# A change to a kernel

A Trainium2 kernel in raw Bass. Each change is traced through the code before it is run; then its result is given, and at the end why.

## The inputs

From the reference program:

~~~python
D_MODEL = 1024
BATCH = 1
SEQ = 512
DEPTH = 4
N_MIXERS = 3
N_A_LAYERS = (DEPTH + 2) // 3
N_B_LAYERS = (DEPTH + 1) // 3
N_C_LAYERS = DEPTH // 3
NORM_EPS = 1e-6
NEG_BIG = -1e30
LB_FLOOR = 1e-30
A_WIDTH = D_MODEL
A_HEAD_DIM = 128
A_HEADS = A_WIDTH // A_HEAD_DIM
A_CHUNK = 64
B_HEAD_DIM = 64
B_HEADS = D_MODEL // B_HEAD_DIM
B_WIDTH = B_HEADS * B_HEAD_DIM
DILATED_GROUPS = ((128, 1), (512, 4), (2048, 16))
B_N_GROUPS = len(DILATED_GROUPS)
ALIBI_MAX_EXP = 8.0
C_WIDTH = D_MODEL
C_CHUNK = 128
C_GROUPS = 8
C_GROUP_DIM = C_WIDTH // C_GROUPS
kernel_name = 'hybrid_hgrn2_dilated_gmlp'
_drawn_inputs = setup_inputs
def setup_inputs(seed: int = 0) -> dict:
    key = jax.random.key(seed)
    ks = jax.random.split(key, 16)
    nrm = jax.random.normal
    f32 = jnp.float32
    return {
        'x': nrm(ks[0], (BATCH, SEQ, D_MODEL), f32),
        'norm_w': 1.0 + 0.02 * nrm(ks[1], (DEPTH, D_MODEL), f32),
        'a_w_in': nrm(ks[2], (N_A_LAYERS, D_MODEL, 4 * A_WIDTH), f32) * D_MODEL ** -0.5,
        'a_lower_bounds': 0.1 * nrm(ks[3], (N_A_LAYERS, A_WIDTH), f32),
        'a_o_norm_w': 1.0 + 0.02 * nrm(ks[4], (N_A_LAYERS, A_HEAD_DIM), f32),
        'a_w_out': nrm(ks[5], (N_A_LAYERS, A_WIDTH, D_MODEL), f32) * A_WIDTH ** -0.5,
        'b_w_in': nrm(ks[6], (N_B_LAYERS, D_MODEL, (3 * B_N_GROUPS + 1) * B_WIDTH), f32) * D_MODEL ** -0.5,
        'b_q_norm_w': 1.0 + 0.02 * nrm(ks[7], (N_B_LAYERS, B_N_GROUPS, B_HEAD_DIM), f32),
        'b_k_norm_w': 1.0 + 0.02 * nrm(ks[8], (N_B_LAYERS, B_N_GROUPS, B_HEAD_DIM), f32),
        'b_w_out': nrm(ks[9], (N_B_LAYERS, B_WIDTH, D_MODEL), f32) * B_WIDTH ** -0.5,
        'c_w_in': nrm(ks[10], (N_C_LAYERS, D_MODEL, 3 * C_WIDTH), f32) * D_MODEL ** -0.5,
        'c_v_norm_w': 1.0 + 0.02 * nrm(ks[11], (N_C_LAYERS, C_WIDTH), f32),
        'c_v_norm_b': 0.02 * nrm(ks[12], (N_C_LAYERS, C_WIDTH), f32),
        'c_w_s': nrm(ks[13], (N_C_LAYERS, C_GROUPS, C_CHUNK, C_CHUNK), f32) * C_CHUNK ** -0.5,
        'c_b_s': 1.0 + 0.1 * nrm(ks[14], (N_C_LAYERS, C_GROUPS, C_CHUNK), f32),
        'c_w_out': nrm(ks[15], (N_C_LAYERS, C_WIDTH, D_MODEL), f32) * C_WIDTH ** -0.5,
    }
def setup_inputs(seed=0):
    import zlib
    import numpy as np
    out = dict(_drawn_inputs(seed))
    spreads = {}
    factors = {'a_lower_bounds': 8.0,
     'a_o_norm_w': 3.845,
     'b_q_norm_w': 8.0,
     'b_k_norm_w': 8.0,
     'c_v_norm_w': 8.0,
     'c_v_norm_b': 8.0}
    for name, (base, spread) in spreads.items():
        noise = np.random.default_rng([zlib.crc32(name.encode()), seed]).standard_normal(out[name].shape)
        drawn = base * np.exp(spread * noise) if base else spread * noise
        out[name] = __import__('jax').numpy.asarray(drawn.astype(out[name].dtype))
    for name, factor in factors.items():
        out[name] = (out[name] * factor).astype(out[name].dtype)
    return out
~~~

## The kernel

This version passes the check below. Parts that the changes do not touch are left out, as marked.

~~~python
from contextlib import ExitStack
import numpy as np
import concourse.bass as bass
from concourse import mybir
F32 = mybir.dt.float32
F32R = mybir.dt.float32r
U8 = mybir.dt.uint8
ALU = mybir.AluOpType
ACT = mybir.ActivationFunctionType
AX = mybir.AxisListType.X
P = 128
D = 1024
S = 512
KT = D // P
TT = S // P
HEADS = D // P
# ... lines 17 to 22 left out
B_PARTS = (0, 1, 3, 4, 5, 6, 7, 8, 2, 9)
A_CHUNKS, B_CHUNKS, OUT_CHUNKS = len(A_PARTS), len(B_PARTS), 8
# ... lines 25 to 30 left out
C_V_CHUNKS, C_UG_CHUNKS = 8, 16
# ... lines 32 to 37 left out
B_UNITS = 12
B_BANKS = B_UNITS + 2
B_TURNS = 7
QK_TURNS = (0, 1, 3, 5, 7, 9, 11)
B_SLOTS = 4
SLOT_AT = (8, 28, 44, 60, 76, 92)
# ... lines 44 to 46 left out
ACC_OF = (HEADS * A_CHUNKS, HEADS * B_BANKS, 4 * TT + C_UG_CHUNKS, HEADS * A_CHUNKS)
# ... lines 48 to 62 left out
    last = C_V_CHUNKS + C_UG_CHUNKS - 2
    return pair_ring(c) if c < last else (2, 5)[c - last]
def shape_constants():
    ident = np.eye(P, dtype=np.float32)
# ... lines 67 to 76 left out
        at = P * TT + n * 64 * TT
        masks[:, at:at + 64 * TT] = np.tile(own.astype(np.uint8), (1, TT))
    i, j = np.arange(P)[:, None], np.arange(P)[None, :]
    before = np.where(j >= i, j - i - P, MASKED)
# ... lines 81 to 89 left out
def build(nc, x, norm_w, a_w_in, a_lower_bounds, a_o_norm_w, a_w_out, b_w_in, b_q_norm_w, b_k_norm_w,
# ... lines 91 to 95 left out
    def sem(name):
        return ctx.enter_context(nc.semaphore(name))
    with ctx:
# ... lines 99 to 107 left out
        ident = sb("ident", [P, P])
# ... lines 109 to 115 left out
        def carve(start, *shape):
            n = int(np.prod(shape))
            assert start + n <= 17008
            v = scratch[:, start:start + n]
            if len(shape) == 2:
                v = v.rearrange("p (a b) -> p a b", a=shape[0])
            if len(shape) == 3:
                v = v.rearrange("p (a b c) -> p a b c", a=shape[0], b=shape[1])
            return v, start + n
        at = 0
        a_q, at = carve(at, 2, S)
        a_k, at = carve(at, 2, S)
        a_t, at = carve(at, 2, 2 * S)
        a_v, at = carve(at, 2, S)
        a_gate, at = carve(at, 2, S)
        a_sig, at = carve(at, 3, S)
        a_vt, at = carve(at, TT, P)
        a_sd, at = carve(at, TT, P)
        a_kt, at = carve(at, 3, P)
        a_st, at = carve(at, 3, P)
        a_sq, at = carve(at, TT, P)
        a_on, at = carve(at, TT, P)
        a_ss, at = carve(at, 3, TT)
        a_qk, at = carve(at, S + S // 2)
# ... lines 140 to 142 left out
        at = 0
        b_raw, at = carve(at, B_UNITS, 256)
        b_qk, at = carve(at, 6, S)
        b_v, at = carve(at, 2, 2 * TT, P)
        b_v0, at = carve(at, TT, P)
        b_vf, at = carve(at, S)
        b_g, at = carve(at, 2, S)
        b_sg, at = carve(at, S)
# ... lines 151 to 157 stand in the diff
        b_d = b_lse[:, 0]
        b_ss, at = carve(at, B_UNITS * 4)
        b_rs, at = carve(at, B_UNITS * 4)
        b_m, at = carve(at, 4 * B_SLOTS)
        b_l, at = carve(at, 4 * B_SLOTS)
        b_rl, at = carve(at, 4 * B_SLOTS)
        b_lnl, at = carve(at, 4 * B_SLOTS)
        slope = sb("slope", [P, 48])
        at = 0
        c_v, at = carve(at, TT, D)
        c_base, at = carve(at, HEADS, P)
        c_ones, at = carve(at, P)
        c_ws, at = carve(at, HEADS, P)
        c_wt, at = carve(at, HEADS, P)
        c_bs, at = carve(at, HEADS, P)
        c_sp, at = carve(at, S)
        c_x2, at = carve(at, 2, S)
        c_z, at = carve(at, 2, S)
        c_u, at = carve(at, 2, S)
        c_g, at = carve(at, 2, S)
        c_st, at = carve(at, TT, 12)
        c_mv, at = carve(at, TT, 4)
        causal, at = carve(at, P)
        ps = [ctx.enter_context(nc.psum_tensor(f"ps{n}", [P, S], F32)) for n in range(8)]
        acc = ps[0:2]
        score = ps[2:4]
        turn = ps[4:6]
# ... lines 185 to 190 left out
        s_x = [sem(f"s_x{t}") for t in range(TT)]
        s_normw = sem("s_normw")
# ... lines 193 to 198 stand in the diff
        vec_step = sem("vec_step")
        rstd_done = sem("rstd_done")
# ... lines 201 to 214 left out
        acc_ready = sem("acc_ready")
# ... lines 216 to 252 left out
        s_biased = sem("s_biased")
        m_done = sem("m_done")
        e_done = sem("e_done")
        pT_ready = sem("pT_ready")
# ... lines 257 to 259 left out
        vf_done = sem("vf_done")
# ... lines 261 to 275 left out
        bgate_done = sem("bgate_done")
# ... lines 277 to 306 left out
        def static(v):
            return isinstance(v, int)
        def iterations(eng, body, peeled=0):
            body(0, 0, True, False, False)
            body(0, 1, True, True, False)
            with eng.Fori(1, HEADS // 2 - peeled) as j:
                body(j, 0, True, True, True)
                body(j, 1, True, True, True)
            for j in range(HEADS // 2 - peeled, HEADS // 2):
                body(j, 0, True, True, True)
                body(j, 1, True, True, True)
            body(HEADS // 2, 0, False, True, True)
            body(HEADS // 2, 1, False, False, True)
        def terms(a, b):
            return ((a[0], b[0]), (a[1], b[0]), (a[0], b[1]))
        def h_part(buf, n, t, half):
            ks = slice(half * 4, half * 4 + 4)
# ... lines 324 to 337 left out
        def keys_from(u):
            return P if u == 0 else 0
# ... lines 340 to 350 left out
        def _(sp):
# ... lines 352 to 362 left out
            def load_layer(n, w, parts):
                per = len(parts)
                def body(j, par, proj, mix, end):
# ... lines 366 to 380 left out
            for n in range(layers):
# ... lines 382 to 391 left out
                if n == 2:
# ... lines 393 to 395 left out
                    sp.dma_start(c_bs, c_b_s[0:1].to_broadcast([P, HEADS, P])).then_inc(s_cvec, 16)
# ... lines 397 to 405 left out
        def _(pool):
            pool.dma_start(ident[:], c_ident).then_inc(s_ident, 16)
# ... lines 408 to 418 left out
        def _(pe):
# ... lines 420 to 449 left out
            def wide(n, k, tiles):
                pe.wait_ge(y_lo, KT * n + k + 1)
                if k == 0:
                    pe.wait_ge(lo_done, OUT0[n] + 4)
                for t in tiles:
                    last = token_step(wide_bank(n, t)[:], None, k, t)
                    if k == KT - 1:
                        last.then_inc(out_ready, 1)
# ... lines 458 to 468 left out
            def lead_in(n):
# ... lines 470 to 484 left out
                if n == 0:
                    pe.wait_ge(h_lo, 6)
                    pe.wait_ge(s_const, 16 * SMALL_CONSTANTS)
                    nc.tensor.transpose(spare[:, 0:40], vec_rows[:], ident[0:40, 0:40]).then_inc(s_vecT, 1)
                if n != 2:
                    pe.wait_ge(h_lo, 8 * n + 8)
            def v_unit(n, p, t):
# ... lines 492 to 502 left out
                last.then_inc(acc_ready, 1)
            def layer_a(n, idx):
                H0 = HEADS * idx
                def body(j, par, proj, mix, end):
# ... lines 507 to 509 left out
                    later = not static(h) or h > H0
# ... lines 511 to 518 left out
                    def scores(g):
# ... lines 520 to 530 left out
                        if g < 2:
                            cols, to = (slice(0, S), bank[:]) if g == 0 else (slice(S, S + 256), bank[:, 0:256])
# ... lines 533 to 557 left out
                    def values():
                        pe.wait_ge(sd_done, h * 8 + 8)
                        pe.wait_ge(st_step, h * 3 + 3)
                        if later:
                            pe.wait_ge(on_done, h)
                        for t in range(TT):
                            to = obank[:, t * P:(t + 1) * P]
                            last = nc.tensor.matmul(to, a_sd[:, t], a_vt[:, t], start=True, stop=(t == 0))
                            if t:
                                last = nc.tensor.matmul(to, a_q[:, prev, t * P:(t + 1) * P], a_st[:, t - 1],
                                                        start=False, stop=True)
                        last.then_inc(o_ready, 1)
# ... lines 570 to 586 left out
                    steps = {}
# ... lines 588 to 604 left out
                    for ks in range(len(A_PARTS) * KT):
                        c, k = divmod(ks, KT)
                        if proj and static(i) and i == 0 and c < 2:
                            last = feature_step(acc[c][:, 256:S], a_ring(par, c), k, slice(256, S))
                            if k == KT - 1:
                                last.then_inc(acc_ready, 1)
                        elif proj:
# ... lines 612 to 615 left out
                            if k == KT - 1:
                                last.then_inc(acc_ready, 1)
                        for step in steps.get(ks, ()):
                            step()
                iterations(pe, body)
            def layer_b(n):
                def body(j, par, proj, mix, end):
                    i = j * 2 + par
# ... lines 624 to 630 stand in the diff
                        else:
                            pe.wait_ge(vf_done, h + 1)
                        if b >= 2:
                            pe.wait_ge(qkT_done, h * B_TURNS + (b - 1))
                        elif later:
                            pe.wait_ge((w_copied, w_diff)[b], h)
                        for t in range(TT):
                            of = b_raw[:, g * 4 + t, part * P:(part + 1) * P] if b < 6 else b_vf[:, t * P:(t + 1) * P]
                            last = nc.tensor.transpose(turn[b % 2][:, t * P:(t + 1) * P], of, ident[:])
                        last.then_inc(qkT_ready, 1)
                    def scores(w):
# ... lines 642 to 644 left out
                        if w or later:
                            pe.wait_ge(s_biased, h * B_SLOTS + w)
                        for k in range(2):
# ... lines 648 to 650 left out
                            for g in (1, 2) if stream else (0,):
                                for e in range(2):
                                    head = slice(e * 64, e * 64 + 64)
                                    if stream:
                                        to, keys = slice((g - 1) * P, g * P), tile
                                    else:
                                        to, keys = slice(keys_from(u), 2 * P), slice(max(t - 1, 0) * P, (t + 1) * P)
                                    last = nc.tensor.matmul(slot_half(score[e], k)[:, to], b_qk[head, 2 * g, tile],
# ... lines 659 to 661 left out
                    def turn_p(w):
                        pe.wait_ge(p_done, h * B_SLOTS + (w + 1))
                        for e in range(2):
                            if w == 0:
                                pe.wait_ge(qkT_done, h * B_TURNS + B_TURNS)
                            else:
# ... lines 668 to 674 stand in the diff
                        pe.wait_ge(pT_act, h * B_SLOTS + (w + 1))
                        pe.wait_ge(pT_dve, h * B_SLOTS + (w + 1))
                        if w % 2 == 0 and later:
# ... lines 678 to 680 left out
                        for at in range(keys_from(w), 4 * P, P):
# ... lines 682 to 690 left out
                    def turn_lse():
                        pe.wait_ge(lse_done, h + 1)
                        pe.wait_ge(pT_act, h * B_SLOTS + B_SLOTS)
                        pe.wait_ge(pT_dve, h * B_SLOTS + B_SLOTS)
                        for stream in range(2):
                            for t in range(TT):
                                tile = slice(t * P, (t + 1) * P)
                                last = nc.tensor.transpose(turn[stream][:, tile], b_lse[:, stream, tile], ident[:])
                            last.then_inc(lseT_ready, 1)
                    def bank_free(v):
                        if v >= 2:
                            pe.wait_ge(u_act, i * 12 + (v - 1))
# ... lines 703 to 728 stand in the diff
                            bank = acc[v % 2]
                            if k == 0:
# ... lines 731 to 736 left out
                            else:
                                g, t = divmod(v, TT)
                                half = b_half(par, g) * HALF
                                parts = 3 if g else 2
# ... lines 741 to 746 stand in the diff
            def layer_c(n):
                def turn_weights():
                    pe.wait_ge(cw_masked, 1)
                    pe.wait_ge(h_lo, 8 * n + 8)
                    for g in range(HEADS):
                        last = nc.tensor.transpose(turn[g // 4][:, g % 4 * P:(g % 4 + 1) * P], c_ws[:, g], ident[:])
                    last.then_inc(cwT_ready, 1)
                def weight_sums():
                    pe.wait_ge(cwT_done, 1)
                    pe.wait_ge(c_ones_done, 1)
                    for half in range(2):
                        last = nc.tensor.matmul(turn[half][:], c_ones, c_wt[:, half * 4:half * 4 + 4],
# ... lines 759 to 769 left out
                for p in range(LAYER_IN[n] // 2):
# ... lines 771 to 779 left out
                    for c in range(2):
# ... lines 781 to 789 left out
                        last.then_inc(acc_ready, 1)
# ... lines 791 to 810 left out
        def _(act):
# ... lines 812 to 821 left out
            def split_out(n, chunks):
                for c in chunks:
                    at = OUT0[n] + c
                    split_hi(at % RAW, 16 * (at // RAW + 1), OUT_RING[c], None)
# ... lines 826 to 829 left out
            def square(n, t):
# ... lines 831 to 839 left out
                nc.scalar.activation(stat[:, 4 + t:5 + t], stat[:, t:t + 1], ACT.Sqrt, scale=1.0 / D,
                                     bias=eps[:]).then_inc(root_done, 1)
# ... lines 842 to 873 left out
            def split_y(n, k):
                act.wait_ge(y_done, KT * n + k + 1)
                nc.scalar.activation(op_hi[:, k], y[:, k], ACT.Copy).then_inc(y_hi, 1)
# ... lines 877 to 881 left out
            def layer_a(n, idx):
                H0, A0, per = HEADS * idx, ACC0[n], len(A_PARTS)
                def body(j, par, proj, mix, end):
                    i = j * 2 + par
                    h = i + (H0 - 1)
                    later = not static(h) or h > H0
                    if mix:
                        act.wait_ge(acc_ready, i * 4 + A0)
# ... lines 890 to 903 left out
                    if proj:
# ... lines 905 to 907 left out
                        else:
                            act.wait_ge(acc_ready, i * 4 + A0)
                        split_chunks(IN0[n], per, j, par, (2, 3), a_ring)
                        act.wait_ge(acc_ready, i * 4 + (A0 + 1))
# ... lines 912 to 917 left out
                        act.wait_ge(acc_ready, i * 4 + (A0 + 2))
# ... lines 919 to 933 left out
                    if proj:
                        act.wait_ge(acc_ready, i * 4 + (A0 + 3))
# ... lines 936 to 938 left out
                    if mix:
# ... lines 940 to 945 left out
                        if not static(h) or h > 0:
                            act.wait_ge(rs_done, h)
                        nc.scalar.activation(a_ss[:, 1], a_ss[:, 0], ACT.Sqrt, scale=1.0 / P,
                                             bias=eps[:]).then_inc(oroot_done, 1)
                iterations(act, body)
            def layer_b(n):
                B0, per = ACC0[n], len(B_PARTS)
                def body(j, par, proj, mix, end):
                    i = j * 2 + par
# ... lines 955 to 961 stand in the diff
                        g, part = divmod(b, 2)
                        col = 18 + 3 * part + g
                        of, to = turn[b % 2][:], b_qk[:, b]
                        if g == 0:
                            of, to = by_residue(turn[b % 2]), by_token(to)
                        nc.scalar.activation(to, of, ACT.Copy, scale=vec[:, col:col + 1]).then_inc(qkT_done, 1)
                    def v_out():
                        act.wait_ge(qkT_ready, h * B_TURNS + B_TURNS)
                        if later:
# ... lines 971 to 984 stand in the diff
                        act.wait_ge(pT_ready, h * 8 + (2 * w + 1))
                        if w or later:
                            act.wait_ge(bo_ready, h * B_SLOTS + w)
                        first = keys_from(w)
                        nc.scalar.activation(b_pt[:, 0, first:], turn[0][:, first:], ACT.Copy).then_inc(pT_act, 1)
                    def log_sums():
                        act.wait_ge(e_done, h * 16 + 16)
                        if later:
                            act.wait_ge(lse_done, h)
                        nc.scalar.activation(b_lnl, b_l, ACT.Ln).then_inc(lnl_done, 1)
                    def weight_copy():
                        act.wait_ge(lseT_ready, h * 2 + 1)
                        if later:
                            act.wait_ge(mg_mul, h)
                        nc.scalar.activation(b_w, turn[0][:], ACT.Copy).then_inc(w_copied, 1)
                    def weight():
                        act.wait_ge(w_diff, h + 1)
                        nc.scalar.activation(b_w, b_w, ACT.Sigmoid, scale=-1.0).then_inc(w_sig, 1)
                    def dilated_out():
                        act.wait_ge(bo_ready, h * B_SLOTS + B_SLOTS)
                        if later:
                            act.wait_ge(mg_add, h)
                        nc.scalar.activation(by_token(b_t), by_residue(spare), ACT.Copy).then_inc(t_copied, 1)
                    def gate_sigmoid():
                        act.wait_ge(bgate_done, h + 1)
                        if later:
                            act.wait_ge(y_done, h + KT * n)
                        nc.scalar.activation(b_sg, b_g[:, prev], ACT.Sigmoid).then_inc(sg_done, 1)
                    def unit(u):
                        bank = acc[u % 2]
                        act.wait_ge(acc_ready, i * B_BANKS + (B0 + u + 1))
# ... lines 1016 to 1018 left out
                        if u == TT and not (static(i) and i < 2):
                            act.wait_ge(bo_ready, i * B_SLOTS - B_SLOTS)
# ... lines 1021 to 1023 left out
                    def group0_v():
                        act.wait_ge(acc_ready, i * B_BANKS + (B0 + B_UNITS + 1))
                        if mix:
                            act.wait_ge(qkT_ready, h * B_TURNS + B_TURNS)
                        nc.scalar.activation(by_token(b_vf), by_residue(acc[0]), ACT.Copy).then_inc(vf_done, 1)
                    def gate():
                        act.wait_ge(acc_ready, i * B_BANKS + (B0 + B_UNITS + 2))
                        if not (static(i) and i < 2):
                            act.wait_ge(bg_done, i - 1)
                        nc.scalar.activation(by_token(b_g[:, par]), by_residue(acc[1]), ACT.Copy).then_inc(bgate_done, 1)
                    def roots():
                        act.wait_ge(u_dve, i * 12 + 12)
                        if not (static(i) and i == 0):
                            act.wait_ge(qn_done, i * 3)
                        nc.scalar.activation(b_rs, b_ss, ACT.Sqrt, scale=1.0 / 64, bias=eps[:]).then_inc(broot_done, 1)
                    def chunks(cs, free):
# ... lines 1040 to 1045 stand in the diff
                            split_out(n, (c,))
                        else:
                            split_chunks(IN0[n], per, j if par == 0 else j + 1, 1 - par, (c,), b_ring)
                    plan = []
                    if proj:
                        first = static(i) and i == 0
# ... lines 1052 to 1058 stand in the diff
                        plan.append((41, lambda: chunks((7,), None)))
                        plan.append((49, lambda: chunks((8,), None)))
                        plan.append((66, lambda: chunks((9,), 8)))
                        plan.append((74, lambda: next_chunk(0)))
                        plan.append((82, lambda: next_chunk(1)))
                        if static(i) and i == HEADS - 1:
                            plan.append((98.2, lambda: act.wait_ge(acc_ready, i * B_BANKS + (B0 + B_UNITS))))
                            plan.append((98.3, lambda: split_out(n, (2, 3))))
# ... lines 1067 to 1069 left out
                        plan.append((112, gate))
                        plan.append((99, roots))
                    if mix:
# ... lines 1073 to 1091 stand in the diff
            def layer_c(n):
                C0 = ACC0[n]
                def weights_out():
                    act.wait_ge(cwT_ready, 1)
                    for half in range(2):
                        last = nc.scalar.activation(c_wt[:, half * 4:half * 4 + 4],
                                                    turn[half][:].rearrange("p (g c) -> p g c", g=4), ACT.Copy)
# ... lines 1099 to 1106 left out
                for p in range(LAYER_IN[n] // 2):
                    def next_pair():
# ... lines 1109 to 1111 left out
                        else:
                            act.wait_ge(acc_ready, before)
# ... lines 1114 to 1118 left out
                    if p < 4:
                        for t in range(TT):
                            u = 4 * p + t
                            act.wait_ge(acc_ready, C0 + u + 1)
# ... lines 1123 to 1126 left out
                    if p == 4:
                        for t in range(TT):
                            act.wait_ge(cms_done, t + 1)
                            nc.scalar.activation(c_mv[:, t, 2:3], c_mv[:, t, 1:2], ACT.Sqrt,
                                                 bias=eps[:]).then_inc(croot_done, 1)
                    g = p - 4
                    act.wait_ge(acc_ready, C0 + 16 + 2 * g + 1)
                    gelu(16 + g, acc[0][:], S)
                    act.wait_ge(acc_ready, C0 + 16 + 2 * g + 2)
# ... lines 1136 to 1160 left out
        def _(dve):
# ... lines 1162 to 1167 left out
            def split_lo_out(n, c):
                split_lo((OUT0[n] + c) % RAW, OUT_RING[c], OUT0[n] + c)
# ... lines 1170 to 1197 left out
            def split_y(n, k):
                dve.wait_ge(y_hi, KT * n + k + 1)
                nc.vector.tensor_tensor(op_lo[:, k], y[:, k], op_hi[:, k].bitcast(F32),
                                        ALU.subtract).then_inc(y_lo, 1)
            def residual(n):
                def add(u):
                    if u < WIDE:
                        t, cols, of = u, slice(0, 512), wide_bank(n, u)[:]
                    else:
                        b, t = NARROW[u - WIDE]
                        cols, of = slice(512 + b * 256, 768 + b * 256), acc[u % 2][:, 0:256]
                    dve.wait_ge(out_ready, OUT_UNITS * n + u + 1)
                    nc.vector.tensor_tensor(xt[:, t, cols], xt[:, t, cols], of, ALU.add).then_inc(x_new, 1)
# ... lines 1211 to 1227 left out
            def bounds():
                steps = [0]
                def step(ins):
                    steps[0] += 1
                    ins.then_inc(bound_step, 1)
                    dve.wait_ge(bound_step, steps[0])
# ... lines 1234 to 1253 left out
            def layer_a(n, idx):
# ... lines 1255 to 1259 left out
                def body(j, par, proj, mix, end):
# ... lines 1261 to 1263 left out
                    later = not static(h) or h > H0
                    def gate():
                        dve.wait_ge(g_act, h + 1)
                        nc.vector.tensor_tensor(a_gate[:, prev], acc[1][:], a_sig[:, 1], ALU.mult).then_inc(gate_done, 1)
# ... lines 1268 to 1316 left out
                    def keep(g):
# ... lines 1318 to 1322 left out
                        else:
                            m = 1 << (g - 1)
                            to = a_sd.rearrange("p t (b u m) -> p (t b) u m", u=2, m=m)[:, :, 1, :]
                            mask = a_mask[:, S + (g - 1) * 256:S + g * 256].rearrange("p (b m) -> p b m", m=m)
                            of = score[g % 2][:, 0:256].rearrange("p (b m) -> p b m", m=m)
# ... lines 1328 to 1340 left out
                    def o_norm():
                        dve.wait_ge(sq_done, h + 1)
                        nc.vector.tensor_reduce(a_ss[:, 0], a_sq, AX, ALU.add).then_inc(oms_done, 1)
# ... lines 1344 to 1351 left out
                    def into_y():
                        dve.wait_ge(oT_ready, h)
                        nc.vector.scalar_tensor_tensor(y[:, i - 2], turn[1][:], vec[:, 16 + idx:17 + idx],
                                                       a_gate[:, par], ALU.mult, ALU.mult).then_inc(y_done, 1)
# ... lines 1356 to 1391 left out
            def layer_b(n):
                B0 = ACC0[n]
                dve.wait_ge(s_dist, 16)
                def body(j, par, proj, mix, end):
# ... lines 1396 to 1398 left out
                    later = not static(h) or h > 0
                    def unit(u):
# ... lines 1401 to 1407 left out
                        nc.vector.tensor_reduce(b_ss[:, u * 4:u * 4 + 4], b_sq.rearrange("p (c d) -> p c d", c=4),
                                                AX, ALU.add).then_inc(u_dve, 1)
                    def norm_qk():
# ... lines 1411 to 1413 left out
                        for g in range(3):
                            q = b_raw[:, g * 4:g * 4 + 4].rearrange("p t (c d) -> p (t c) d", c=4)
                            r = b_rs[:, g * 16:g * 16 + 16].unsqueeze(2).to_broadcast([P, 16, 64])
# ... lines 1417 to 1424 stand in the diff
                                to = slice((g - 1) * P, g * P) if stream else slice(0, 2 * P)
                                dist = b_dist[:, 2 * P * stream:][:, to]
# ... lines 1427 to 1461 stand in the diff
                    def p_out(w):
                        dve.wait_ge(pT_ready, h * 8 + (2 * w + 2))
                        if w or later:
                            dve.wait_ge(bo_ready, h * B_SLOTS + w)
                        first = keys_from(w)
                        nc.vector.tensor_copy(b_pt[:, 1, first:], turn[1][:, first:]).then_inc(pT_dve, 1)
                    def log_weights():
                        dve.wait_ge(lnl_done, h + 1)
                        dve.wait_ge(m_done, h * B_SLOTS + B_SLOTS)
                        if later:
                            dve.wait_ge(lseT_ready, h * 2)
                        nc.vector.tensor_tensor(b_lse.rearrange("p s (c d) -> p (s c) d", d=64),
                                                b_lnl.unsqueeze(2).to_broadcast([P, 16, 64]),
                                                b_m.unsqueeze(2).to_broadcast([P, 16, 64]),
                                                ALU.subtract).then_inc(lse_done, 1)
                    def weight_difference():
                        dve.wait_ge(lseT_ready, h * 2 + 2)
                        dve.wait_ge(w_copied, h + 1)
                        nc.vector.tensor_tensor(by_token(b_w), by_residue(turn[1]), by_token(b_w),
                                                ALU.subtract).then_inc(w_diff, 1)
                    def merge_subtract():
                        dve.wait_ge(bo_ready, h * B_SLOTS + 2)
                        dve.wait_ge(t_copied, h + 1)
                        nc.vector.tensor_tensor(b_d, obank[:], b_t, ALU.subtract).then_inc(mg_sub, 1)
                    def gate():
                        dve.wait_ge(sg_done, h + 1)
                        nc.vector.tensor_tensor(b_sg, b_sg, b_g[:, prev], ALU.mult).then_inc(bg_done, 1)
                    def into_y():
                        dve.wait_ge(mg_sub, h + 1)
                        dve.wait_ge(w_sig, h + 1)
                        nc.vector.tensor_tensor(b_d, b_d, b_w, ALU.mult).then_inc(mg_mul, 1)
                        dve.wait_ge(mg_mul, h + 1)
                        nc.vector.tensor_tensor(b_d, b_d, b_t, ALU.add).then_inc(mg_add, 1)
# ... lines 1495 to 1500 stand in the diff
                            plan.append((8 * u + 8.5, lambda u=u: unit(u)))
                        plan.append((101, norm_qk))
                        for c, at in ((3, 6.0), (4, 12.0), (5, 36.0), (6, 40.0), (7, 45.0), (8, 53.0), (9, 69.0)):
                            plan.append((at, lambda c=c: split_lo_chunk(IN0[n], len(B_PARTS), j, par, c, b_ring)))
                        if not (static(i) and i == 0):
                            plan.append((3.0, lambda: split_lo_chunk(IN0[n], len(B_PARTS), j, par, 2, b_ring)))
                        if static(i) and i == HEADS - 1:
                            for c, at in ((0, 78.0), (1, 86.0), (2, 102.0), (3, 103.0)):
                                plan.append((at, lambda c=c: split_lo_out(n, c)))
                        else:
# ... lines 1511 to 1522 stand in the diff
                        plan.append((88, weight_difference))
# ... lines 1524 to 1532 stand in the diff
            def layer_c(n):
                nc.vector.memset(c_ones, 1.0).then_inc(c_ones_done, 1)
                dve.wait_ge(s_cvec, 48)
                nc.vector.tensor_tensor(c_ws, c_ws, causal.unsqueeze(1).to_broadcast([P, HEADS, P]),
                                        ALU.mult).then_inc(cw_masked, 1)
                def bases():
                    dve.wait_ge(c_sums_ready, 1)
                    for g in range(HEADS):
                        last = nc.vector.scalar_tensor_tensor(c_base[:, g], turn[g // 4][:, g % 4 * P:(g % 4 + 1) * P],
                                                              vec[:, 32 + g:33 + g], c_bs[:, g], ALU.mult, ALU.add)
                    last.then_inc(c_base_done, 1)
                def gelu(u, bank, width, to, meanwhile=()):
# ... lines 1545 to 1555 left out
                    nc.vector.tensor_tensor(to, z, bank, ALU.mult).then_inc(gelu_done, 1)
# ... lines 1557 to 1656 left out
~~~

## The check

Each version is built for the chip and then run in the instruction-level simulator with its race detector on. The run must end, and the outputs must be finite and agree with the reference within bounds. A version can fail by a data race, a semaphore race, a deadlock, NaN or inf, wrong values, a read of memory that it has not written, or a refusal by the build. The simulator fills memory that was never written with NaN and refuses most reads of bytes that still belong to an earlier tile.

## Change 1, to the kernel above

~~~diff
--- before.py
+++ after.py
@@ -151,7 +151,9 @@
         b_w, at = carve(at, S)
         b_t, at = carve(at, S)
         b_sq, at = carve(at, 256)
-        b_s, at = carve(at, 2, 2, 256)
+        b_s0, at = carve(at, 2, 2, 256)
+        b_s1, at = carve(at, 2, 2, 256)
+        b_s = (b_s0, b_s1)
         b_pt, at = carve(at, 2, S)
         b_dist, at = carve(at, 4 * P)
         b_lse, at = carve(at, 2, S)
@@ -193,6 +195,7 @@
         raw_landed = [sem(f"raw_landed{n}") for n in range(RAW)]
         hi_done = sem("hi_done")
         lo_done = sem("lo_done")
+        h_free = sem("h_free")
         s_vecT = sem("s_vecT")
         s_bact = sem("s_bact")
         bound_step = sem("bound_step")
@@ -624,7 +627,7 @@
                     h = i - 1
                     prev = 1 - par
                     later = not static(h) or h > 0
-                    def turn_qk(b):
+                    def turn_qk(b, h=h, later=later):
                         g, part = divmod(b, 2)
                         if b < 6:
                             pe.wait_ge(qn_done, h * 3 + (g + 1))
@@ -668,7 +671,7 @@
                                 pe.wait_ge((pT_act, pT_dve)[e], h * B_SLOTS + w)
                             for at in range(keys_from(w), 4 * P, P):
                                 k, key = divmod(at, 2 * P)
-                                last = nc.tensor.transpose(turn[e][:, at:at + P], b_s[:, k, e, key:key + P], ident[:])
+                                last = nc.tensor.transpose(turn[e][:, at:at + P], b_s[w % 2][:, k, e, key:key + P], ident[:])
                             last.then_inc(pT_ready, 1)
                     def values(w):
                         stream = w // 2
@@ -703,26 +706,62 @@
                             pe.wait_ge(u_dve, i * 12 + (v - 1))
                         elif not (static(i) and i == 0):
                             pe.wait_ge((vf_done, bgate_done)[v], i)
+                    def first_half(*ks):
+                        for k in ks:
+                            if k == 0:
+                                pe.wait_ge(vf_done, h + 1)
+                                pe.wait_ge(bgate_done, h + 1)
+                            wide(n, k, (0, 1))
+                    def second_half(*ks):
+                        pe.wait_ge(s_biased, h * B_SLOTS + B_SLOTS)
+                        for k in ks:
+                            wide(n, k, (2, 3))
+                    if mix and not proj:
+                        scores(0)
+                        turn_qk(2)
+                        turn_qk(3)
+                        first_half(0)
+                        turn_qk(4)
+                        scores(1)
+                        turn_qk(5)
+                        first_half(1, 2)
+                        turn_qk(6)
+                        first_half(3)
+                        turn_p(0)
+                        scores(2)
+                        first_half(4)
+                        turn_p(1)
+                        values(0)
+                        scores(3)
+                        first_half(5)
+                        values(1)
+                        first_half(6)
+                        turn_p(2)
+                        second_half(0)
+                        values(2)
+                        second_half(1)
+                        turn_p(3)
+                        second_half(2, 3)
+                        turn_lse()
+                        values(3)
+                        second_half(4, 5, 6)
+                        return
                     steps = {}
                     if mix:
                         for b in range(B_TURNS):
                             steps.setdefault(QK_TURNS[b], []).append(lambda b=b: turn_qk(b))
                         for s in range(B_SLOTS + 2):
                             at = steps.setdefault(SLOT_AT[s], [])
+                            if s < B_SLOTS:
+                                at.append(lambda w=s: scores(w))
                             if 1 <= s <= B_SLOTS:
                                 at.append(lambda w=s - 1: turn_p(w))
                             if s >= 2:
                                 at.append(lambda w=s - 2: values(w))
-                            if s < B_SLOTS:
-                                at.append(lambda w=s: scores(w))
-                            if not proj:
-                                tiles = (0, 1) if s < 3 else (2, 3)
-                                for k in ((1, 2), (3, 4), (5, 6), (), (0, 1, 2), (4, 5, 6))[s]:
-                                    at.append(lambda k=k, tiles=tiles: wide(n, k, tiles))
                         steps[86] = [turn_lse]
-                        if not proj:
-                            steps[4] = [lambda: wide(n, 0, (0, 1))]
-                            steps[86].insert(0, lambda: wide(n, 3, (2, 3)))
+                    if static(i) and i == HEADS - 1:
+                        steps[106] = [lambda: turn_qk(0, i, True)]
+                        steps[109] = [lambda: turn_qk(1, i, True)]
                     for ks in range(B_BANKS * KT):
                         v, k = divmod(ks, KT)
                         if proj:
@@ -741,6 +780,8 @@
                                 last = token_step(bank[:, 0:parts * P], slice(half, half + parts), k, t)
                             if k == KT - 1:
                                 last.then_inc(acc_ready, 1)
+                            elif v == B_BANKS - 1 and static(i) and i == HEADS - 1:
+                                last.then_inc(h_free, 1)
                         for step in steps.get(ks, ()):
                             step()
                 iterations(pe, body)
@@ -955,7 +996,7 @@
                     h = i - 1
                     later = not static(h) or h > 0
                     prev = 1 - par
-                    def qk_out(b):
+                    def qk_out(b, h=h, later=later):
                         act.wait_ge(qkT_ready, h * B_TURNS + (b + 1))
                         if later:
                             act.wait_ge(s_ready, h * 8)
@@ -971,14 +1012,14 @@
                             act.wait_ge(bo_ready, h * B_SLOTS - 2)
                         nc.scalar.activation(b_v0, turn[0][:].rearrange("p (t c) -> p t c", t=TT),
                                              ACT.Copy).then_inc(qkT_done, 1)
-                    def exps(w):
+                    def exps(w, units):
                         act.wait_ge(m_done, h * B_SLOTS + (w + 1))
                         if later:
                             act.wait_ge(l_done, h * B_SLOTS + (w + 1 - B_SLOTS))
-                        for k in range(2):
+                        for k in units:
                             u = 2 * w + k
                             for e in range(2):
-                                p = b_s[:, k, e, keys_from(u):]
+                                p = b_s[w % 2][:, k, e, keys_from(u):]
                                 nc.scalar.activation(p, p, ACT.Exp, bias=b_m[:, 2 * u + e:2 * u + e + 1],
                                                      accum_out=b_l[:, 2 * u + e:2 * u + e + 1]).then_inc(e_done, 1)
                     def p_out(w):
@@ -1040,6 +1081,36 @@
                         if free is not None:
                             act.wait_ge(acc_ready, i * B_BANKS + (B0 + free))
                         split_chunks(IN0[n], per, j, par, cs, b_ring)
+                    def freed_y(k):
+                        act.wait_ge(h_free, k + 1)
+                        split_y(n, k)
+                    if mix and not proj:
+                        both = (0, 1)
+                        qk_out(2)
+                        qk_out(3)
+                        freed_y(4)
+                        exps(0, both)
+                        qk_out(4)
+                        qk_out(5)
+                        v_out()
+                        exps(1, both)
+                        p_out(0)
+                        freed_y(5)
+                        split_out(n, (4,))
+                        p_out(1)
+                        exps(2, both)
+                        freed_y(6)
+                        split_out(n, (5,))
+                        p_out(2)
+                        exps(3, both)
+                        log_sums()
+                        p_out(3)
+                        gate_sigmoid()
+                        weight_copy()
+                        dilated_out()
+                        weight()
+                        split_out(n, (6,))
+                        return
                     def next_chunk(c):
                         act.wait_ge(acc_ready, i * B_BANKS + (B0 + 8))
                         if static(i) and i == HEADS - 1:
@@ -1052,7 +1123,7 @@
                         if first:
                             plan.append((1, lambda: act.wait_ge(out_ready, OUT_UNITS)))
                         else:
-                            plan.append((1.5, lambda: chunks((2,), -2)))
+                            plan.append((2.5, lambda: chunks((2,), -2)))
                         plan.append((4.5, lambda: chunks((3,), None)))
                         plan.append((9.5, lambda: chunks((4,), None)))
                         plan.append((33, lambda: chunks((5, 6), 4)))
@@ -1073,19 +1144,19 @@
                         for b in range(B_TURNS):
                             plan.append((QK_TURNS[b] + 1, v_out if b == 6 else lambda b=b: qk_out(b)))
                         for w in range(B_SLOTS):
-                            plan.append((SLOT_AT[w] + 4, lambda w=w: exps(w)))
+                            plan.append((SLOT_AT[w] + 4, lambda w=w: exps(w, (0,) if w == 0 else (0, 1))))
                             plan.append((SLOT_AT[w + 1] + 0.8, lambda w=w: p_out(w)))
+                        plan.append((16.1, lambda: exps(0, (1,))))
                         plan.append((68, log_sums))
                         plan.append((87, weight_copy))
                         plan.append((93, dilated_out))
                         plan.append((69, gate_sigmoid))
                         plan.append((89, weight))
-                    if mix and not proj:
-                        plan.append((0.1, lambda: act.wait_ge(acc_ready, B0 + ACC_OF[n])))
-                        for k, at in enumerate((0.2, 4.2, 6.5, 15, 16, 31.5, 32)):
-                            plan.append((at, lambda k=k: split_y(n, k)))
-                        for c in (4, 5, 6):
-                            plan.append((9 * c + 7, lambda c=c: split_out(n, (c,))))
+                    if static(i) and i == HEADS - 1:
+                        plan.append((107, lambda: qk_out(0, i, True)))
+                        plan.append((110, lambda: qk_out(1, i, True)))
+                        for k in range(4):
+                            plan.append((111 + k / 10, lambda k=k: freed_y(k)))
                     for _, step in sorted(plan, key=lambda p: p[0]):
                         step()
                 iterations(act, body, peeled=1)
@@ -1417,8 +1488,9 @@
                             nc.vector.tensor_tensor(q, q, r, ALU.mult).then_inc(qn_done, 1)
                     def bias(w):
                         stream = w // 2
-                        if w or later:
-                            dve.wait_ge(pT_ready, h * 8 + 2 * w)
+                        to_s = b_s[w % 2]
+                        if w > 1 or later:
+                            dve.wait_ge(pT_ready, h * 8 + 2 * (w - 1))
                         for e in range(2):
                             dve.wait_ge(s_ready, h * 8 + (2 * w + e + 1))
                             for g in (1, 2) if stream else (0,):
@@ -1427,35 +1499,37 @@
                                 ratio = slope[:, bass.ds(h * 2 + (16 * g + e), 1)]
                                 of = score[e][:].rearrange("p (k c) -> p k c", k=2)
                                 if w == 0:
-                                    nc.vector.scalar_tensor_tensor(b_s[:, 0, e, P:], dist[:, P:], ratio, of[:, 0, P:],
+                                    nc.vector.scalar_tensor_tensor(to_s[:, 0, e, P:], dist[:, P:], ratio, of[:, 0, P:],
                                                                    ALU.mult, ALU.add)
-                                    last = nc.vector.scalar_tensor_tensor(b_s[:, 1, e], dist, ratio, of[:, 1],
+                                    last = nc.vector.scalar_tensor_tensor(to_s[:, 1, e], dist, ratio, of[:, 1],
                                                                           ALU.mult, ALU.add)
                                 else:
                                     dist = dist.unsqueeze(1).to_broadcast([P, 2, dist.shape[1]])
-                                    last = nc.vector.scalar_tensor_tensor(b_s[:, :, e, to], dist, ratio, of[:, :, to],
+                                    last = nc.vector.scalar_tensor_tensor(to_s[:, :, e, to], dist, ratio, of[:, :, to],
                                                                           ALU.mult, ALU.add)
                         last.then_inc(s_biased, 1)
+                    def peak(w):
+                        of = b_s[w % 2]
                         dve.wait_ge(s_biased, h * B_SLOTS + (w + 1))
                         if w == 0:
-                            nc.vector.tensor_reduce(b_m[:, 0:2], b_s[:, 0, :, P:], AX, ALU.max, negate=True)
-                            last = nc.vector.tensor_reduce(b_m[:, 2:4], b_s[:, 1], AX, ALU.max, negate=True)
+                            nc.vector.tensor_reduce(b_m[:, 0:2], of[:, 0, :, P:], AX, ALU.max, negate=True)
+                            last = nc.vector.tensor_reduce(b_m[:, 2:4], of[:, 1], AX, ALU.max, negate=True)
                         else:
-                            last = nc.vector.tensor_reduce(b_m[:, 4 * w:4 * w + 4], b_s.rearrange("p k e c -> p (k e) c"),
+                            last = nc.vector.tensor_reduce(b_m[:, 4 * w:4 * w + 4], of.rearrange("p k e c -> p (k e) c"),
                                                            AX, ALU.max, negate=True)
                         last.then_inc(m_done, 1)
                     def normalise(w):
-                        of = slice(4 * w, 4 * w + 4)
+                        of, p = slice(4 * w, 4 * w + 4), b_s[w % 2]
                         dve.wait_ge(e_done, h * 16 + (4 * w + 4))
                         nc.vector.reciprocal(b_rl[:, of], b_l[:, of]).then_inc(l_done, 1)
                         dve.wait_ge(l_done, h * B_SLOTS + (w + 1))
                         if w == 0:
-                            nc.vector.tensor_tensor(b_s[:, 0, :, P:], b_s[:, 0, :, P:],
+                            nc.vector.tensor_tensor(p[:, 0, :, P:], p[:, 0, :, P:],
                                                     b_rl[:, 0:2].unsqueeze(2).to_broadcast([P, 2, P]), ALU.mult)
-                            last = nc.vector.tensor_tensor(b_s[:, 1], b_s[:, 1],
+                            last = nc.vector.tensor_tensor(p[:, 1], p[:, 1],
                                                            b_rl[:, 2:4].unsqueeze(2).to_broadcast([P, 2, 2 * P]), ALU.mult)
                         else:
-                            p = b_s.rearrange("p k e c -> p (k e) c")
+                            p = p.rearrange("p k e c -> p (k e) c")
                             last = nc.vector.tensor_tensor(p, p, b_rl[:, of].unsqueeze(2).to_broadcast([P, 4, 2 * P]),
                                                            ALU.mult)
                         last.then_inc(p_done, 1)
@@ -1495,6 +1569,36 @@
                         dve.wait_ge(mg_add, h + 1)
                         dve.wait_ge(bg_done, h + 1)
                         nc.vector.tensor_tensor(y[:, h], b_d, b_sg, ALU.mult).then_inc(y_done, 1)
+                    if mix and not proj:
+                        bias(0)
+                        peak(0)
+                        split_y(n, 3)
+                        bias(1)
+                        normalise(0)
+                        peak(1)
+                        split_y(n, 4)
+                        p_out(0)
+                        normalise(1)
+                        bias(2)
+                        peak(2)
+                        split_y(n, 5)
+                        p_out(1)
+                        bias(3)
+                        normalise(2)
+                        peak(3)
+                        split_lo_out(n, 4)
+                        split_y(n, 6)
+                        p_out(2)
+                        normalise(3)
+                        split_lo_out(n, 5)
+                        log_weights()
+                        p_out(3)
+                        gate()
+                        weight_difference()
+                        merge_subtract()
+                        into_y()
+                        split_lo_out(n, 6)
+                        return
                     plan = []
                     if proj:
                         for u in range(B_UNITS):
@@ -1511,12 +1615,10 @@
                             nj = j if par == 0 else j + 1
                             for c, at in ((0, 78.0), (1, 86.0)):
                                 plan.append((at, lambda c=c: split_lo_chunk(IN0[n], len(B_PARTS), nj, 1 - par, c, b_ring)))
-                    if mix and not proj:
-                        for c, at in ((4, 48.0), (5, 57.0), (6, 66.0)):
-                            plan.append((at, lambda c=c: split_lo_out(n, c)))
                     if mix:
                         for w in range(B_SLOTS):
                             plan.append((SLOT_AT[w] + 0.5, lambda w=w: bias(w)))
+                            plan.append((SLOT_AT[w] + 0.6, lambda w=w: peak(w)))
                             plan.append((SLOT_AT[w] + 11, lambda w=w: normalise(w)))
                             plan.append((SLOT_AT[w + 1] + 0.9, lambda w=w: p_out(w)))
                         plan.append((72, log_weights))
@@ -1524,9 +1626,9 @@
                         plan.append((94, merge_subtract))
                         plan.append((73, gate))
                         plan.append((95, into_y))
-                    if mix and not proj:
-                        for k, at in enumerate((0.6, 4.6, 7, 17, 17.2, 33, 33.2)):
-                            plan.append((at, lambda k=k: split_y(n, k)))
+                    if static(i) and i == HEADS - 1:
+                        for k in range(3):
+                            plan.append((111 + k / 10, lambda k=k: split_y(n, k)))
                     for _, step in sorted(plan, key=lambda p: p[0]):
                         step()
                 iterations(dve, body, peeled=1)
~~~

### Trace

1. The hunks in diff order.
   - Carve: `b_s` becomes `b_s0` and `b_s1`. Later B buffers move up by 1024 floats.
   - New semaphore `h_free`.
   - PE `turn_qk(b, h=h, later=later)`, and `turn_p` reads `b_s[w % 2]`.
   - PE: a straight-line block for `mix and not proj`, `scores` put ahead of `turn_p` and `values`, `steps[106]` and `steps[109]`, and the `h_free` increment.
   - ACT: `qk_out(b, h, later)`, `exps(w, units)`, `freed_y`, a last block, a move from 1.5 to 2.5, `exps(0)` split, and entries at 107 to 111.3.
   - DVE: `bias` split into `bias` and `peak`, `normalise` on two buffers, a last block, and `split_y` entries at 111.

2. Does the scratch still fit? In floats:
   - b_raw 3072, b_qk 6144, b_v 8192, b_v0 8704, b_vf 9216, b_g 10240, b_sg 10752, b_w 11264, b_t 11776, b_sq 12032.
   - b_s0 13056, b_s1 14080, b_pt 15104, b_dist 15616, b_lse 16640, b_ss and b_rs 16736, and four of 16 give 16800.
   - `assert start + n <= 17008` holds with 208 floats left. In C, `causal` occupies 12992 to 13120, which now lies over b_s0 and b_s1. Its DMA's wait is left out.

3. Does `bias(w)` overwrite a score buffer still being read?
   - `bias(w)` writes `b_s[w % 2]`, last used by slot w-2. It waits `pT_ready, h * 8 + 2 * (w - 1)`, and `turn_p` adds 2 per slot.
   - w=3 waits h*8+4, the end of `turn_p(1)`. w=2 waits h*8+2, the end of `turn_p(0)`. w=0 at h=1 waits 6, the end of `turn_p(2)` of head 0. w=1 waits 8, the end of `turn_p(3)`.
   - These match the buffer parity, so that wait closes it.

4. Are there unwritten cells in b_s0 or b_s1? Slot 0 leaves `[:, 0, e, :P]` of b_s0 unwritten. `peak(0)`, `exps` and `normalise(0)` all start that row at P, and `turn_p(0)` starts at `keys_from(0)` = 128. Slots 1 and 3 write all of b_s1, and slot 2 all of b_s0. Nothing is read before it is written.

5. Does splitting `exps(0)` break a count? Units (0,) at 12 and (1,) at 16.1 add two `e_done` each. `normalise(0)` at 19 waits h*16+4. `v_out`, also at 12, was appended earlier, and the sort is stable. The count is unchanged.

6. Does issuing `scores(s)` first stall the middle heads? At PE step 44, `scores(2)` waits `s_biased` h*4+2, which `bias(1)` at DVE 28.5 gives. `bias(1)` now waits only h*8 of `pT_ready`. Then `turn_p(1)` waits on the `p_out(0)` copies, issued at 28.8 and 28.9. `values(0)` follows, and `p_out(1)` at 44.8 waits on it. There is no cycle in this order.

7. The moved turns for head 7. ACT in the i=7 body runs `qk_out(0, i, True)` at 107. Its first wait is `qkT_ready, h * B_TURNS + (b + 1)` = 7*7+1 = 50. Heads 0 to 6 give 7*7 = 49. The 50th must come from PE's `turn_qk(0, i, True)` in `steps[106]`, guarded by `static(i) and i == HEADS - 1`. Is that guard ever true on PE?

8. `static` is `isinstance(v, int)`.
   - ACT and DVE end with `iterations(act, body, peeled=1)` and `iterations(dve, body, peeled=1)`. Their `Fori(1, 3)` covers j=1, 2, then Python's `range(3, 4)` gives integer j=3. So i=6 and i=7 are static there, and the new entries are emitted.
   - PE's `layer_b` ends with the unchanged context line `iterations(pe, body)`, so peeled=0. `Fori(1, 4)` covers j=1, 2, 3 with j a loop value, and `range(4, 4)` is empty.
   - PE's integer i values are 0, 1, 8 and 9. i=7 is the third trip of the runtime loop at par=1, where `static(i)` is false. The PE guard never holds.

9. What is missing on PE as a result: `steps[106]` and `steps[109]` are never filled, and `elif v == B_BANKS - 1 and static(i) and i == HEADS - 1` never emits `last.then_inc(h_free, 1)`. `h_free` has no increment left. `freed_y(0)` waits for 1 and `freed_y(6)` for 7, with nobody to supply them.

10. Can the last PE block supply the 50th `qkT_ready`?
    - At i=8, h=7 it runs `scores(0)`, then `turn_qk(2)`. `turn_qk(0)` and `turn_qk(1)` do not appear in it.
    - `turn_qk(2)` waits `qkT_done, h * B_TURNS + (b - 1)` = 50 before transposing, and only increments `qkT_ready` afterwards.
    - `qkT_done` reaches 50 only through ACT's `qk_out(0, 7)`, which is itself waiting for `qkT_ready` 50.
    - Whatever the omitted opening lines of `scores` wait for, PE stops no later than `turn_qk(2)`. ACT stops at 107, ahead of `gate` at 112.

11. Remaining places. With the increments present, `h_free` would reach 7, enough for `freed_y(6)`, since k=0..6 each add one. In the new block, `first_half(0)` waits `vf_done` and `bgate_done` 8, both from ACT's i=7 body. `gate` at 112 is behind the stalled wait, so that is a second unmet condition. DVE's `split_y(n, 0)` at 111 waits on `y_hi`, which the stalled ACT never gives.

12. Weighing. The score buffers and scratch space hold on the printed lines. The guard mismatch between PE with peeled=0 and ACT and DVE with peeled=1 is certain on every schedule: PE waits for `qkT_done` 50 while ACT waits for `qkT_ready` 50. The expected first failure is a deadlock at the end of layer B's projections, found as a stopped simulation.

Verdict before the run: it deadlocks (chance of passing: 3 in 100).

### Result

The version deadlocked.

~~~text
DeadlockException: Deadlock detected!
simulate(): machine quiescent with 8 timeline(s) still parked — deadlock:
  Core 0: ACT waits for PE, PE waits for ACT.
  The program has branches, so an instruction said to be still to come may never run.
  Core 0: ACT is stuck at I-8303 (EventSemaphore, just before kernel.py:1008): qkT_ready (Sem170) is 49 and must be >= 50. PE I-3959 (Matmult, kernel.py:642) would add 1, but comes 9 instructions after I-3949, where PE is stuck; 4 more instructions would add to it.
  Core 0: PE is stuck at I-3949 (EventSemaphore, just before kernel.py:661): qkT_done (Sem171) is 49 and must be >= 51. ACT I-8304 (Activation, kernel.py:1008) would add 1, but comes 1 instruction after I-8303, where ACT is stuck; 6 more instructions would add to it.
  Core 0: SP is stuck at I-358 (DMACopy, kernel.py:388): y_lo (Sem134) is 8 and must be >= 16. DVE I-10760 (TensorTensor, kernel.py:1271) would add 1, but DVE is stuck at it; 23 more instructions would add to it.
  Core 0: PL is stuck at I-11959 (EventSemaphore, just after kernel.py:420): barrier_Pool_Activation_PE_DVE_SP_gather (Sem96) is 0 and must be >= 4. SP I-11956 (Drain, just after kernel.py:406) would add 1, but comes 78 instructions after I-358, where SP is stuck; 3 more instructions would add to it.
  Core 0: DVE is stuck at I-10760 (TensorTensor, kernel.py:1271): y_hi (Sem133) is 8 and must be >= 9. ACT I-8310 (Activation, kernel.py:917) would add 1, but comes 5 instructions after I-8303, where ACT 
~~~

## Trying a fix

Steps 7 to 10 found this: ACT's `qkT_ready` stands at 49 against 50 and PE's `qkT_done` at 49 against 51, since no PE guard holds at `i == HEADS - 1`. PE needs `peeled=1`, which revives `steps[106]`, `steps[109]` and `h_free` together.

~~~diff
--- before.py
+++ after.py
@@ -785,5 +785,5 @@
                         for step in steps.get(ks, ()):
                             step()
-                iterations(pe, body)
+                iterations(pe, body, peeled=1)
             def layer_c(n):
                 def turn_weights():
~~~

With i=7 an integer on PE, the two turns raise `qkT_ready` to 50 and 51, and `h_free` climbs to 7 over k=0 to 6. ACT then passes 107 and 110, reaches `gate`, and the last blocks appear to run without a cycle. The risk lies in those never-exercised blocks, in left-out projection lines that now see an integer i, and in the moved scratch buffers. A pass is more likely than not. Chance of passing: 77 in 100.

The patched version passed the check.

The run confirms the cause (the patched version was not run on a chip). `peeled=1` cures the fault and keeps the whole change. It unrolls the trip j=3 of PE's layer B, so that the two turns of head 7, with their waits, and the increments of `h_free` are emitted as the change meant. The 51 above is the message's; the steps had only 50 for `qkT_done`. The left-out lines and moved buffers raised no error, but no run tested those hunks alone.

## Why change 1 failed

A wait needs an increment that is really emitted, and a guard built on `static(i)`, which is `isinstance(v, int)`, is decided while the code is built. The rule comes from the code. Before the change, PE's `turn_qk(0)` and `turn_qk(1)` for head 7 stood under `if mix`, which holds at i = 8 whatever `peeled` is.

A chip would hang too (not run): the Trainium skill's page on debugging hangs lists unsatisfiable semaphore waits as a cause.

The trace in hindsight. Step 8 decided it, by comparing the `peeled` values of the three engines; steps 7 and 10 supplied the 49 and 50 that the message prints for `qkT_ready`.

Step 12 is false in "PE waits for `qkT_done` 50": PE stood at 51, at the matmul in `scores(0)`, before `turn_qk(2)` and its 50. That wait is likely among the lines left out; step 10's bound, "no later than `turn_qk(2)`", holds.

Step 11's `y_hi` doubt is confirmed. Steps 9 and 11 also name `h_free` and `bgate_done`; neither stops the patched version, since the same line emits the increments and frees ACT. The `causal` overlap of step 2 rests on left-out lines, and the patched version keeps it.

To carry over. When a change adds steps under `static(i) and i == HEADS - 1` on several engines, check each engine's `iterations` call for the `peeled` value that makes that i a Python integer; otherwise one engine can emit the wait while another never emits its increment.
